# A change to a kernel

A Trainium2 kernel in raw Bass. Each change is traced through the code before it is run; then its result is given, and at the end why.

## The inputs

From the reference program:

~~~python
D_MODEL = 2048
BATCH = 1
SEQ = 256
DEPTH = 1
PLE_DIM = 256
MIX_WIDTH = D_MODEL
LRU_WIDTH = MIX_WIDTH // 2
LRU_BLOCKS = 16
LRU_BLOCK_DIM = LRU_WIDTH // LRU_BLOCKS
CONV_WIDTH = 4
LRU_C = 8.0
HEAD_DIM = 64
N_HEADS = (MIX_WIDTH - LRU_WIDTH) // HEAD_DIM
N_KV = 4
HEADS_PER_KV = N_HEADS // N_KV
KV_W = N_KV * HEAD_DIM
CMP_LEN = 32
CMP_STRIDE = 16
CMP_HIDDEN = 256
SEL_BLOCK = 64
N_SELECT = 16
N_LOCAL_FORCED = 2
WINDOW = 512
Q_BLOCK = 128
SEL_Q_CHUNK = 32
N_BUCKETS = 32
MAX_DISTANCE = 128
D_FF = 4 * D_MODEL
NORM_EPS = 1e-6
NEG_INF = -1e30
FORCE_SCORE = 1e4
IN_SIZES = (LRU_WIDTH, LRU_WIDTH, N_HEADS * HEAD_DIM, KV_W, KV_W, KV_W, KV_W, KV_W, KV_W, 3 * N_HEADS)
IN_DIM = sum(IN_SIZES)
SPLIT_POINTS = tuple(int(v) for v in np.cumsum(IN_SIZES)[:-1])
DEPTH_2 = 2
N_EVEN = (DEPTH_2 + 1) // 2
N_ODD = DEPTH_2 // 2
SB_HEADS = 8
SB_HEAD_DIM = 128
SB_WIDTH = SB_HEADS * SB_HEAD_DIM
SB_BLOCK = 128
GLA_HEADS = 8
GLA_DK = 64
GLA_DV = 128
GLA_GATE_RANK = 16
def setup_inputs(seed=0):
    out = dict(first_inputs(seed))
    for name, value in second_inputs(seed + 1).items():
        if name != "x":
            out[name + "_2"] = value
    return out
def setup_inputs(seed=0):
    import zlib
    import numpy as np
    out = dict(_drawn_inputs(seed))
    spreads = {}
    factors = {'lru_ba': 8.0,
     'lru_bx': 8.0,
     'cmp_pe_k': 4.219,
     'b_gate_2': 2.683,
     'gla_norm_gain_2': 8.0,
     's5_lambda_re_2': 8.0,
     's5_b_re_2': 2.994,
     's5_b_im_2': 3.067,
     's5_c_re_2': 2.982,
     's5_c_im_2': 3.005}
    for name, (base, spread) in spreads.items():
        noise = np.random.default_rng([zlib.crc32(name.encode()), seed]).standard_normal(out[name].shape)
        drawn = base * np.exp(spread * noise) if base else spread * noise
        out[name] = __import__('jax').numpy.asarray(drawn.astype(out[name].dtype))
    for name, factor in factors.items():
        out[name] = (out[name] * factor).astype(out[name].dtype)
    return out
~~~

## The kernel

This version passes the check below. Parts that the changes do not touch are left out, as marked.

~~~python
import numpy as np
import math
from contextlib import ExitStack
import concourse.bass as bass
from concourse import mybir
F32 = mybir.dt.float32
FR = mybir.dt.float32r
ALU = mybir.AluOpType
ACT = mybir.ActivationFunctionType
AX = mybir.AxisListType
P = 128
T = 256
D = 2048
DT = D // P
HALF = 8
EPS = 1e-6
KB = 1024
LT = 8
NH, NG, HD = 16, 4, 64
# ... lines 20 to 42 left out
    at, table = 0, {}
# ... lines 44 to 56 left out
def build(nc, plan, x_t, stream, columns, p_t, lru_w, onehot, rel_bias, toeplitz, sb_mask, gla_masks,
          gate_up, s5_b, s5_c, out):
    PH, NPAIRS = phases(plan)
    sems = {}
    ctx = ExitStack()
    def sem(name):
        if name not in sems:
            sems[name] = ctx.enter_context(nc.semaphore(name))
        return sems[name]
    BASE = 16640
    def at(name, kib, shape, dtype=F32):
        return nc.alloc_sbuf_tensor_at(name, shape, dtype, offset=BASE + int(kib * KB))
    res = at("res", 0, [P, DT, T])
    act = at("act", 16, [P, DT, 2 * T], FR)
    w_raw = at("w_raw", 48, [P, 4, HALF * P])
    w_hi = at("w_hi", 64, [P, 4, HALF * P], FR)
    w_lo = at("w_lo", 80, [P, 4, HALF * P], FR)
    low = at("low", 96, [P, 2, T])
    ev = at("ev", 98, [P, 2, T])
    fv = at("fv", 100, [P, 2, T])
    sg = at("sg", 102, [P, 2, T])
    rms = at("rms", 104, [P, T])
    ssum = at("ssum", 105, [P, T])
    rstd = at("rstd", 106, [P, T])
    cols = at("cols", 107, [P, NCOL])
# ... lines 82 to 87 stand in the diff
    neg_upper = at("neg_upper", 112.25, [P, P])
    A = 112.75
    z = at("z", A, [P, 50, T])
    lru_x = at("lru_x", A + 38, [P, LT, T])
# ... lines 92 to 110 left out
    lru_n = at("lru_n", A + 78, [P, LT, T])
    pt_cmp = at("pt_cmp", A + 46, [NCMP, 2, 2, T])
    stat = at("stat", A + 50, [P, 256])
    bias = at("bias", 16, [P, NH, 384])
# ... lines 115 to 122 stand in the diff
    zs = at("zs", A + 62, [P, 2, 2, 384])
    se = at("se", A + 68, [P, 2, 2, 384])
    sp = at("sp", A + 74, [P, 2, 384])
    sw = at("sw", A + 77, [P, 2, 384])
# ... lines 127 to 165 left out
    def col(name, n=None):
        a, b = COL[name]
        return cols[:, a:b] if n is None else cols[:, a + n:a + n + 1]
    def gain2(layer, which):
        return lambda k: col("norms2", 64 * layer + 16 * which + k)
    bank = [ctx.enter_context(nc.psum_tensor(f"bank{w}", [P, 512], F32)) for w in range(2)]
# ... lines 172 to 188 left out
    NORM = {n: k for k, n in enumerate(order)}
    acts = [n for n in ["in1", "out1", "mlp", "gate", "in2", "out2", "ffn0", "glu", "ffn1"]
            if n in ("mlp", "ffn0", "ffn1") and n in plan
            or n in ("in1", "out1") and "mix1" in plan or n == "gate" and "ple" in plan
            or n in ("in2", "out2") and "mix2" in plan or n == "glu" and "s5" in plan]
    ACTS = {n: k for k, n in enumerate(acts)}
    adds = [n for n in ["post1", "post_mlp", "gate", "post2", "post_ffn0", "post_s5", "post_ffn1"]
            if n in NORM or n == "gate" and "ple" in plan]
    ADDS = {n: DT * (k + 1) for k, n in enumerate(adds)}
    before = {"in1": 0, "mlp": ADDS.get("post1", 0), "gate": ADDS.get("post_mlp", 0),
              "in2": ADDS.get("gate", 0), "ffn0": ADDS.get("post2", 0), "s5": ADDS.get("post_ffn0", 0),
# ... lines 200 to 206 stand in the diff
    SQUARED, n_ = {}, 0
    for name_ in order:
        if not name_.startswith("post"):
            SQUARED[name_] = n_
            n_ += 8 if name_ in ("lru", "nsa") else DT
    YSQ = {name_: k * (2 * (DT - 1) + 1) for k, name_ in enumerate(POSTS)}
    GROUPS, f_no, y_no = [], 0, 0
    for s, sizes, tag in (("mlp", (16,) * FF1_GROUPS, "1_"), ("ffn0", FF2_GROUPS, "2_0_"),
# ... lines 215 to 220 left out
    F_UP2 = min(f0 for (s, g, n, up, down, f0, y0) in GROUPS if s != "mlp")
    half_loaded = [sem(f"half_loaded{q}") for q in range(4)]
    hi_ready, lo_ready = sem("hi_ready"), sem("lo_ready")
    halves_used, low_copied, drained = sem("halves_used"), sem("low_copied"), sem("drained")
    act_hi, act_ready = sem("act_hi"), sem("act_ready")
    squared, y_squares, sum_spread = sem("squared"), sem("y_squares"), sem("sum_spread")
    root_taken, rstd_ready, scaled = sem("root_taken"), sem("rstd_ready"), sem("scaled")
    res_added = sem("res_added")
# ... lines 229 to 235 stand in the diff
    PRIME = 2
    NCONST = 16 * (5 if "mix1" in plan else 2)
    def x_piece(k):
        return sem(f"x_loaded{k // 4}"), 16
    def stream_ready(name):
        return lambda k: (res_added, before[name] - DT + k + 1) if before[name] else x_piece(k)
    def split_pair(i, step, evacuate, last=False):
# ... lines 243 to 250 left out
    def run_phase(eng, name, step, evacuate, unroll=False, behind=None, alone=False, skip=0, tail=None):
        a, b = PH[name]
        a += skip
        end = b == NPAIRS
        if behind:
            looped = LT if a == 0 else 0
            if looped:
                split_pair(0, step, evacuate)
                with eng.Fori(1, looped) as i:
                    split_pair(i, step, evacuate)
            def with_more(i, w):
                (tail if tail and i == b - 1 else evacuate)(i, w)
                behind(2 * (i - a) + w)
            for i in range(a + looped, b):
                split_pair(i, step, with_more, alone and i == b - 1)
            return
        if unroll:
            for i in range(a, b):
                split_pair(i, step, evacuate, i == NPAIRS - 1)
            return
        if a == 0:
            split_pair(0, step, evacuate)
            a = 1
        with eng.Fori(a, b - 1 if end or tail else b) as i:
            split_pair(i, step, evacuate)
        if end or tail:
            split_pair(b - 1, step, tail or evacuate, end)
# ... lines 278 to 287 left out
    def _(sp_eng):
# ... lines 289 to 292 left out
        g0 = PH["glu"][0]
# ... lines 294 to 311 left out
    def _(s):
# ... lines 313 to 321 left out
        def hi(i, q):
            s.wait_ge(half_loaded[q], 16 * (i + 1))
            if not (isinstance(i, int) and i == 0):
                s.wait_ge(halves_used, 4 * i + (q - 3))
            a(w_hi[:, q, :], w_raw[:, q, :], ACT.Copy).then_inc(hi_ready, 1)
        def copy_low(i, w, n=T, src=bank):
            s.wait_ge(halves_used, 4 * i + (2 * w + 2))
            a(low[:, w, 0:n], src[w][:, n:2 * n], ACT.Copy).then_inc(low_copied, 1)
# ... lines 330 to 332 left out
        def norm(name, src, kt, sq_t, width, ready):
            n = NORM[name]
            for k in range(kt if ready else 0):
                s.wait_ge(*ready(k))
                a(sq_t[:, k, :], src[:, k, :], ACT.Square).then_inc(squared, 1)
            s.wait_ge(sum_spread, n + 1)
            a(rms[:, :], m[5][:, 0:T], ACT.Sqrt, bias=eps_col[:, :], scale=1.0 / width).then_inc(root_taken, 1)
        def root(name):
            s.wait_ge(sum_spread, NORM[name] + 1)
            a(rms[:, :], m[5][:, 0:T], ACT.Sqrt, bias=eps_col[:, :], scale=1.0 / D).then_inc(root_taken, 1)
        def root_table():
            a(no_use[:, :], eps_col[:, :], ACT.Sqrt)
# ... lines 345 to 356 left out
        def act_high(name, src, ready):
            for k in range(DT):
                s.wait_ge(*ready(k))
                a(act[:, k, 0:T], src[:, k, :], ACT.Copy).then_inc(act_hi, 1)
        def scaled_ready(name, first=0):
            return lambda k: (scaled, SCALED[name] + k + 1)
# ... lines 363 to 366 left out
        if "mix1" in plan:
# ... lines 368 to 409 left out
            for lo_c, hi_c, off in ((128, 384, 127), (0, 128, 255)):
                src = bass.AP(toeplitz.tensor, off, [[383, P], [384 * P, NH], [1, hi_c - lo_c]])
# ... lines 412 to 462 left out
            for k in range(8):
                s.wait_ge(scaled, SCALED["lru"] + k + 1)
                a(act[:, k, 0:T], lru_n[:, k, :], ACT.Copy).then_inc(act_hi, 1)
            norm("nsa", z[:, 8:16, :], 8, z[:, 24:32, :], LT * P, lambda k: (sem("o_cp"), 8))
            for k in range(8):
                s.wait_ge(scaled, SCALED["nsa"] + k + 1)
                a(act[:, 8 + k, 0:T], z[:, 24 + k, :], ACT.Copy).then_inc(act_hi, 1)
            run_phase(s, "out1", hi, copy_low, tail=low_tail)
        def up1_low(i, w, src=bank):
            copy_low(i, w, src=src)
            s.wait_ge(f_val, 2 * (i - cur[1]) + (w + cur[2] + 1))
            a(fv[:, w, :], fv[:, w, :], ACT.Square).then_inc(sem("f_square"), 1)
            s.wait_ge(sem("f_square"), 2 * (i - cur[1]) + (w + cur[2] + 1))
            a(ffn[:, 2 * (i - cur[1]) + w, 0:T], fv[:, w, :], ACT.Copy).then_inc(f_hi, 1)
        def up2_low(i, w, src=bank):
            copy_low(i, w, src=src)
            if w == 0:
                s.wait_ge(sem("gate_scaled"), (i - cur[1]) + (cur[2] - F_UP2 + 1))
                a(sg[:, 0, :], ev[:, 0, :], ACT.Silu).then_inc(gate_ready, 1)
            else:
                s.wait_ge(f_val, (i - cur[1]) + (cur[2] + 1))
                a(ffn[:, i - cur[1], 0:T], fv[:, 0, :], ACT.Copy).then_inc(f_hi, 1)
        def feed_forward(layer, name, up_low, post, gain):
# ... lines 486 to 491 stand in the diff
                        for w in range(2):
                            up_low(PH[up][0], w, m)
                    run_phase(s, up, hi, up_low, behind=s5_behind if five else None, skip=1 if g == 0 else 0)
                    if g == LAST_GROUP[layer]:
                        root_table()
                    run_phase(s, down, hi, copy_low, behind=s5_behind_down if five else None, alone=five,
                              tail=low_tail if g == LAST_GROUP[layer] else None)
                    if five:
                        s.wait_ge(lo_ready, 4 * PH["glu"][0])
                        s.dma_start(c_raw[:, :, :, :], s5_c).then_inc(sem("c_loaded"), 16)
        cur = [0, 0, 0]
        def s5_behind(u):
            if u == 0:
                if "ffn0" in plan:
                    s.wait_ge(halves_used, 4 * PH["up2_0_2"][0])
                s.dma_start(b_raw[:, :, :, :], s5_b).then_inc(sem("s5_loaded"), 16)
                a(s5t[:, 0, :], col("log_step"), ACT.Exp).then_inc(sem("s5_par"), 1)
# ... lines 509 to 517 left out
        def b_turned(n, dst):
            s.wait_ge(sem("blhs_mm"), n + 1)
            a(dst[:, (n // 4) % 2, 4 * (n % 4):4 * (n % 4) + 4, :], m[n % 4][:, :].rearrange("p (k c) -> p k c", k=4),
              ACT.Copy).then_inc(sem("blhs_cp"), 1)
        def s5_behind_down(u):
            n = u - 8
            if 0 <= n < 8:
# ... lines 525 to 560 stand in the diff
                s.wait_ge(sem("sbv_mm"), n + 1)
                a(sb_v[:, n // 2, 512 * (n % 2):512 * (n % 2) + 512], m[n][:, :], ACT.Copy).then_inc(sem("sbv_cp"), 1)
            def sb_exp(n):
                s.wait_ge(sem("sb_z"), n + 1)
# ... lines 565 to 574 left out
            for n in range(SBH // 2):
# ... lines 576 to 581 left out
                for j in range(2):
                    s.wait_ge(sem("sb_o"), 2 * n + j + 1)
                    a(z[:, 2 * n + j, :], m[4 + j][:, 0:T], ACT.Copy).then_inc(sem("sb_cp"), 1)
# ... lines 585 to 622 left out
        if "s5" in plan:
            norm("s5", res, DT, u5_sq, D, stream_ready("s5"))
            g0 = PH["glu"][0]
# ... lines 626 to 645 left out
            def gelu(b, n):
# ... lines 647 to 649 left out
                for i in range(4):
                    for even in range(2):
                        q0 = 64 * (i % 2) + 32 * even
                        src = (five_a, five_c)[b][2 * n + i // 2][q0:q0 + 32, 0:(k1 - k0) * width].rearrange("p (k c) -> p k c", c=width)
                        if even:
                            first, end, src = 128 * b, 128 * b + 128, src[:, :, 0:64]
                        else:
                            first, end, src = (127, 256, src) if b else (1, 126, src[:, :, 1:64])
# ... lines 658 to 697 left out
    GATES, n_ = {}, 0
    for name_ in PH:
        GATES[name_] = n_
# ... lines 701 to 705 left out
    def _(v):
# ... lines 707 to 712 left out
        def lo(i, q):
            v.wait_ge(hi_ready, 4 * i + (q + 1))
            e.tensor_tensor(w_lo[:, q, :], w_raw[:, q, :], w_hi[:, q, :].bitcast(F32), ALU.subtract).then_inc(lo_ready, 1)
        def drain(i, w, dst, n=T, src=bank):
            v.wait_ge(low_copied, 2 * i + (w + 1))
# ... lines 718 to 724 stand in the diff
            v.wait_ge(rstd_ready, n + 1)
            def scale(k):
                e.scalar_tensor_tensor(y[:, k, :], y[:, k, :], gain(k), rstd[:, :], ALU.mult, ALU.mult).then_inc(y_scaled, 1)
            scale(0)
            for k in range(DT):
                if k + 1 < DT:
                    scale(k + 1)
                v.wait_ge(y_scaled, base + k + 1)
# ... lines 733 to 738 stand in the diff
        def enter_stage(post, post_gain, pre, gain):
            first = PH[FIRST[pre]][0]
            lo(first, 3)
            def low_part(k):
                v.wait_ge(act_hi, DT * ACTS[pre] + k + 1)
                e.scalar_tensor_tensor(act[:, k, T:2 * T], res[:, k, :], gain(k), act[:, k, 0:T].bitcast(F32),
                                       ALU.mult, ALU.subtract).then_inc(act_ready, 1)
# ... lines 746 to 748 left out
            v.wait_ge(root_taken, NORM[pre] + 1)
            e.reciprocal(rms[:, :], rms[:, :]).then_inc(rstd_ready, 1)
            lo(first + 1, 2)
            v.wait_ge(rstd_ready, NORM[pre] + 1)
        def norm(name, src, kt, gain, dst):
            n = NORM[name]
            v.wait_ge(root_taken, n + 1)
            e.reciprocal(rstd[:, :], rms[:, :]).then_inc(rstd_ready, 1)
            v.wait_ge(rstd_ready, n + 1)
            for k in range(kt):
                e.scalar_tensor_tensor(dst[:, k, :], src[:, k, :], gain(k), rstd[:, :],
                                       ALU.mult, ALU.mult).then_inc(scaled, 1)
# ... lines 761 to 765 left out
        def store(name, dst, first=0):
            def evacuate(i, w):
                drain(i, w, dst[:, 2 * (i - PH[name][0]) + w, :])
            return evacuate
        def drain_last(i, dst, add=None):
# ... lines 771 to 912 left out
        def up1(i, w, src=bank):
            drain(i, w, ev[:, w, :], src=src)
            v.wait_ge(drained, 2 * i + (w + 1))
            v.wait_ge(f_ready, 2 * (i - cur[1]) + (w + cur[2] + 1))
            e.scalar_tensor_tensor(fv[:, w, :], ev[:, w, :], 0.0, rms[:, :], ALU.max, ALU.mult).then_inc(f_val, 1)
        def up2(i, w, src=bank):
            drain(i, w, ev[:, w, :], src=src)
            v.wait_ge(drained, 2 * i + (w + 1))
            e.tensor_tensor(ev[:, w, :], ev[:, w, :], rms[:, :], ALU.mult).then_inc(sem(("gate_scaled", "up_scaled")[w]), 1)
            if w == 1:
                v.wait_ge(sem("up_scaled"), (i - cur[1]) + (cur[2] - F_UP2 + 1))
                v.wait_ge(gate_ready, (i - cur[1]) + (cur[4] + 1))
                v.wait_ge(f_ready, (i - cur[1]) + (cur[2] + PRIME))
                e.tensor_tensor(fv[:, 0, :], sg[:, 0, :], ev[:, 1, :], ALU.mult).then_inc(f_val, 1)
        def down_more(i, w):
            v.wait_ge(y_acc, 2 * (i - cur[1]) + (w + cur[3] + 1))
            drain(i, w, ev[:, w, :])
        cur = [0, 0, 0, 0, 0]
        def down_tail(i, w):
# ... lines 932 to 934 left out
            v.wait_ge(y_acc, cur[3] + PRIME)
            drain_last(i, y[:, DT - 1, :], y[:, DT - 1, :])
            square_last()
        cur = [0, 0, 0, 0, 0]
        def feed_forward(layer, name, up_fn, post, post_gain, gain):
            enter_stage(post, post_gain, name, gain)
# ... lines 941 to 946 stand in the diff
                        for w in range(2):
                            up_fn(PH[up][0], w, m)
                    run_phase(v, up, lo, up_fn, behind=s5_behind if five else None, skip=1 if g == 0 else 0)
                    cur[1] = PH[down][0]
                    run_phase(v, down, lo, down_more if g else store(down, y), behind=s5_behind_down if five else None,
                              alone=five, tail=down_tail if g == LAST_GROUP[layer] else None)
        def s5_behind(u):
# ... lines 954 to 957 left out
            if u == 0:
                v.wait_ge(sem("s5_par"), 1)
                e.tensor_tensor(t5(1), t5(0), col("lam_re"), ALU.mult).then_inc(sem("s5_ang"), 1)
# ... lines 961 to 1017 left out
        def bands(q, stage):
            r = q % 2
            dst, c_re, c_im = ((bl_dia, 13, 14), (b_dia, 16, 18))[q // 2]
            for h_ in range(2):
# ... lines 1022 to 1031 left out
                else:
                    v.wait_ge(sem("b_first"), 2 * q + h_ + 1)
                    v.wait_ge(sem("b_second"), 2 * q + h_ + 1)
                    e.tensor_tensor(band, band, b_tmp[pr, :, :], ALU.add if r else ALU.subtract).then_inc(sem("b_done"), 1)
            if stage == 2:
# ... lines 1037 to 1065 stand in the diff
                    v.wait_ge(sem("sb_ex"), 2 * n - 2)
                for j in range(2):
                    v.wait_ge(sem("sb_s"), 2 * n + j + 1)
                    e.scalar_tensor_tensor(zs[:, b, j, :], m[j][:, 0:384], 128 ** -0.5, mask_sb[:, :], ALU.mult, ALU.add).then_inc(sem("sb_zs"), 1)
# ... lines 1070 to 1073 left out
            for k in range(4):
                e.tensor_scalar(gl[:, k, :], bank[k // 2][:, T * (k % 2):T * (k % 2) + T], col("b_gate", k), None, ALU.add).then_inc(sem("gla_gl"), 1)
# ... lines 1076 to 1138 left out
        if "s5" in plan:
# ... lines 1140 to 1207 left out
            def glu(i, w):
                drain(i, w, ev[:, w, :])
                if w == 1:
                    v.wait_ge(drained, 2 * i + 2)
                    v.wait_ge(gate_ready, (i - PH["glu"][0]) + (GATES["glu"] + 1))
                    e.tensor_tensor(y[:, i - PH["glu"][0], :], sg[:, 0, :], ev[:, 1, :], ALU.mult).then_inc(sem("glu_y"), 1)
            def glu_tail(i, w):
                if w == 0:
                    glu(i, w)
                else:
                    drain_last(i, ev[:, 1, :])
                    v.wait_ge(gate_ready, GATES["glu"] + DT)
                    e.tensor_tensor(y[:, DT - 1, :], sg[:, 0, :], ev[:, 1, :], ALU.mult).then_inc(sem("glu_y"), 1)
# ... lines 1221 to 1227 left out
    def _(g):
        e = nc.gpsimd
        e.memset(ones[:, :], 1.0).then_inc(setup, 1)
        e.memset(neg_ones[:, :], -1.0).then_inc(setup, 1)
        e.memset(eps_col[:, :], EPS).then_inc(setup, 1)
        e.memset(ident[:, :], 0.0).then_inc(sem("ident0"), 1)
        g.wait_ge(sem("ident0"), 1)
        e.affine_select(out=ident[:, :], in_=ident[:, :], compare_op=ALU.not_equal, fill=1.0, base=0,
# ... lines 1236 to 1242 stand in the diff
                e.tensor_tensor(act[:, k, T:2 * T], src(k), act[:, k, 0:T].bitcast(F32), ALU.subtract).then_inc(act_ready, 1)
        def s5_zero():
            g.wait_ge(act_ready, DT * (ACTS["ffn0"] + 1))
            e.memset(bl_dia[:, :, :, :], 0.0).then_inc(sem("b_zero"), 1)
        def square_sum(name, begin, ready):
            g.wait_ge(sum_spread, NORM[name])
            e.memset(ssum[:, :], 0.0).then_inc(y_squares, 1)
            for k in range(DT - 1):
# ... lines 1251 to 1253 left out
                e.tensor_tensor(sq[:, k, :], y[:, k, :], y[:, k, :], ALU.mult).then_inc(y_squares, 1)
                g.wait_ge(y_squares, YSQ[name] + 2 * k + 2)
                e.tensor_tensor(ssum[:, :], ssum[:, :], sq[:, k, :], ALU.add).then_inc(y_squares, 1)
        for k in range(0, DT, 4):
            g.wait_ge(*x_piece(k))
        if "mix1" in plan:
# ... lines 1260 to 1263 left out
            square_sum("post1", lambda i, w: None, lambda i, w: (drained, 2 * i + (2 * PH["out1"][0] + w + 1)))
        def feed_forward(layer, name, paired):
            for (s_, gr, n, up, down, f0, y0) in GROUPS:
                if s_ != layer:
                    continue
                def f_low(tile, w):
                    g.wait_ge(f_hi, f0 + 1 + tile)
                    e.tensor_tensor(ffn[:, tile, T:2 * T], fv[:, w, :], ffn[:, tile, 0:T].bitcast(F32), ALU.subtract).then_inc(f_ready, 1)
# ... lines 1272 to 1280 left out
                def accumulate(i, w):
                    g.wait_ge(drained, 2 * i + (2 * PH[down][0] + w + 1))
                    e.tensor_tensor(y[:, 2 * i + w, :], y[:, 2 * i + w, :], ev[:, w, :], ALU.add).then_inc(y_acc, 1)
                if name == "ffn0" and gr == 2:
                    g.wait_ge(halves_used, 4 * PH[down][0])
                    e.memset(b_dia[:, :, :, :], 0.0).then_inc(sem("b_zero"), 1)
                if gr == LAST_GROUP[layer]:
                    square_sum("post_" + name, accumulate, lambda i, w: (y_acc, 2 * i + (PRIME + y0 + w + 1)))
                elif gr:
                    with g.Fori(0, DT // 2) as i:
                        for w in range(2):
                            accumulate(i, w)
# ... lines 1293 to 1308 stand in the diff
                size = 2 << l
                if l >= 2:
                    g.wait_ge(sem("lv_exp"), l - 1)
                cv = cum[:, :, :].rearrange("p k t -> p (k t)").rearrange("p (n b) -> p n b", b=size)
                e.tensor_tensor((dif, dif1)[l % 2][:, :].rearrange("p (n b) -> p n b", b=size), cv,
                                cv[:, :, size // 2 - 1:size // 2].to_broadcast([P, 1024 // size, size]), ALU.subtract).then_inc(sem("lv_sub"), 1)
            act_low("out2", lambda k: z[:, k, :], range(8))
            g.wait_ge(sem("lv_done"), 2 * LEVELS)
            g.wait_ge(sem("gn_si"), 1)
            def gate(k):
                g.wait_ge(sem("gn_o"), k + 1)
                e.tensor_tensor(z[:, 8 + k, :], z[:, 8 + k, :], z[:, 40 + k, :], ALU.mult).then_inc(sem("gn_y"), 1)
# ... lines 1321 to 1333 left out
            square_sum("post2", lambda i, w: None, lambda i, w: (drained, 2 * i + (2 * PH["out2"][0] + w + 1)))
# ... lines 1335 to 1347 left out
    def _(pe):
        mm = nc.tensor.matmul
        def unit(i, w, x, kt, n=T, tile_ready=None, two_back=False):
            if two_back:
                pe.wait_ge(drained, 2 * (i - 1) + (w - 1))
            elif not (isinstance(i, int) and i == 0):
                pe.wait_ge(drained, 2 * i + (w - 1))
            hk = kt // 2
            for h in range(2):
                q = 2 * w + h
                pe.wait_ge(lo_ready, 4 * i + (q + 1))
                for k in range(hk):
                    wt = slice(k * P, (k + 1) * P)
                    if tile_ready:
                        pe.wait_ge(*tile_ready(h * hk + k))
                    mm(bank[w][:, 0:2 * n], w_hi[:, q, wt], x(h * hk + k, 0, 2 * n), start=(h == 0 and k == 0), stop=False)
                for k in range(hk):
                    wt = slice(k * P, (k + 1) * P)
# ... lines 1366 to 1373 stand in the diff
                if k == DT - 1:
                    last.then_inc(sum_spread, 1)
            for h in range(2):
                pe.wait_ge(lo_ready, 4 * i + 3 + h)
                for k8 in range(HALF):
                    k = HALF * h + k8
                    wt = slice(k8 * P, k8 * P + P)
                    pe.wait_ge(act_ready, DT * ACTS[pre] + k + 1)
                    for w in range(2):
                        mm(m[w][:, :], w_hi[:, 2 * w + h, wt], act[:, k, :], start=(k == 0), stop=False)
                    for w in range(2):
# ... lines 1385 to 1397 stand in the diff
                    for w in range(2):
                        unit(i, w, x, kt)
                return
            unit(start, 0, x, kt, tile_ready=tile_ready)
            if behind and start:
                behind(0)
            unit(start, 1, x, kt)
            if behind and start:
                behind(1)
            looped = end if not behind else LT if start == 0 else start + 1
            if looped > start + 1:
                with pe.Fori(start + 1, looped) as i:
                    for w in range(2):
                        unit(i, w, x, kt)
            for i in range(looped, end):
                for w in range(2):
                    unit(i, w, x, kt)
                    behind(2 * (i - start) + w)
        x_act = lambda k, a_, b_: act[:, k, a_:b_]
# ... lines 1417 to 1434 left out
        def norm(name, squares=None, kt=DT):
            if squares is None:
                pe.wait_ge(y_squares, YSQ[name] + 2 * (DT - 1) + 1)
                mm(m[5][:, 0:T], ones[:, :], ssum[:, :], start=True, stop=False)
                pe.wait_ge(last_square, POSTS.index(name) + 1)
                mm(m[5][:, 0:T], ones[:, :], sq[:, DT - 1, :], start=False, stop=True).then_inc(sum_spread, 1)
                return
            for k in range(kt):
                pe.wait_ge(squared, SQUARED[name] + k + 1)
                last = mm(m[5][:, 0:T], ones[:, :], squares[:, k, :], start=(k == 0), stop=(k == kt - 1))
            last.then_inc(sum_spread, 1)
        def act_tile(name):
            return lambda k: (act_ready, DT * ACTS[name] + k + 1)
        pe.wait_ge(setup, 5)
        pe.wait_ge(consts, NCONST)
        if "mix1" in plan:
# ... lines 1451 to 1546 left out
            pe.wait_ge(root_taken, NORM["lru"] + 1)
# ... lines 1548 to 1557 left out
            norm("nsa", z[:, 24:32, :], 8)
            gemm("out1", x_act, 16, act_tile("out1"))
            norm("post1")
        def feed_forward(layer, name):
            for (s_, g_, n, up, down, f0, y0) in GROUPS:
                if s_ != layer:
                    continue
# ... lines 1565 to 1596 stand in the diff
                                               z[:, 16 + 4 * (n % 2) + k, 128 * (n // 2):128 * (n // 2) + 128], ident[:, :])
                last.then_inc(sem("sbv_mm"), 1)
            pe.wait_ge(sem("mix2_loaded"), 32)
            for k in range(4):
                last = mm(bank[k // 2][:, T * (k % 2):T * (k % 2) + T], w_gu[:, 128 * k:128 * k + 128], z[0:16, 48, :], start=True, stop=True)
            last.then_inc(sem("gl_mm"), 1)
            pe.wait_ge(sem("sbv_cp"), 4)
            def sb_scores(n):
                for j in range(2):
# ... lines 1606 to 1609 left out
                    mm(m[j][:, T:384], z[:, 8 + h, 128:T], z[:, h, 128:T], start=True, stop=True).then_inc(sem("sb_s"), 1)
            sb_scores(0)
            for n in range(SBH // 2):
# ... lines 1613 to 1615 left out
                for j in range(2):
# ... lines 1617 to 1620 left out
                    mm(m[2 + j][:, T:384], neg_upper[:, :], sp[:, j, T:384], start=True, stop=True).then_inc(sem("sb_u"), 1)
# ... lines 1622 to 1630 left out
            def gla_scores(it):
# ... lines 1632 to 1647 left out
                for n in range(2 if r == 2 else 4):
                    o = m[2 + it % 2][:, 128 * n:128 * n + 128]
                    if r == 0 and n < 2:
                        src = z[:, 32 + h, 128 * n:128 * n + 128]
                    else:
                        src = v_first[:, it % 2, n, :]
                    last = nc.tensor.transpose(o, src, ident[:, :])
                last.then_inc(sem("gv_mm"), 1)
            def gla_results(it):
# ... lines 1657 to 1662 left out
                for n in range(2 if r == 2 else 4):
                    if r == 0 and n < 2:
                        dst = o[:, 128 * n:128 * n + 128]
                    else:
                        dst = tokens(o[:, 0:T], 2 << (4 * r + n - 2), True)
# ... lines 1668 to 1684 left out
        if "s5" in plan:
# ... lines 1686 to 1695 left out
            def inputs(b):
                for rnd in range(4):
                    dst = (five_a, five_b)[rnd % 2]
# ... lines 1699 to 1716 left out
            def outputs(b):
# ... lines 1718 to 1724 left out
                for kt in range(DT):
# ... lines 1726 to 1731 left out
                    dst, per = (five_c, 7) if b else (five_a, 8)
# ... lines 1733 to 1766 left out
def weight_stream(plan, w):
# ... lines 1768 to 1770 left out
        at = table[name][0] * 4
# ... lines 1772 to 1790 left out
    if "ple" in plan:
        pj = tiles(w["proj"])
        put("proj", pj.reshape(2, 8, P, 2, P).transpose(0, 2, 1, 3, 4).reshape(2, P, 16, P))
        put("gate", tiles(w["gate"]))
# ... lines 1795 to 1822 left out
def kernel(plan=PLAN, **inputs):
# ... lines 1824 to 1863 left out
    lru = np.stack([a["lru_wa"][0], a["lru_wx"][0]]).reshape(2, LT, 2, HD, HD).transpose(2, 3, 0, 1, 4).reshape(P, 2, LT, HD)
# ... lines 1865 to 1880 left out
    args["toeplitz"] = nc.dram_tensor("toeplitz", (NH, P, 384), F32, kind="Internal").ap()
    out = nc.dram_tensor("out", (D, T), F32, kind="ExternalOutput").ap()
    build(nc, plan, out=out, **args)
    r = run(nc, [arrays], core_ids=[0])
    return np.ascontiguousarray(r.results[0]["out"].T)[None]
~~~

## The check

Each version is built for the chip and then run in the instruction-level simulator with its race detector on. The run must end, and the outputs must be finite and agree with the reference within bounds. A version can fail by a data race, a semaphore race, a deadlock, NaN or inf, wrong values, a read of memory that it has not written, or a refusal by the build. The simulator fills memory that was never written with NaN and refuses most reads of bytes that still belong to an earlier tile.

## Change 1, to the kernel above

~~~diff
--- before.py
+++ after.py
@@ -82,6 +82,7 @@
     eps_col = at("eps_col", 110.5625, [P, 1])
     lru_c = at("lru_c", 110.59375, [P, LT])
     no_use = at("no_use", 110.65625, [P, 1])
+    counted = at("counted", 110.6875, [P, 2])
     ident = at("ident", 110.75, [P, P])
     ones = at("ones", 111.25, [P, P])
     neg_ones = at("neg_ones", 111.75, [P, P])
@@ -115,8 +116,10 @@
     ffn = at("ffn", A, [P, DT, 2 * T], FR)
     y = at("y", A + 38, [P, DT, T])
     sq = at("sq", A + 54, [P, DT, T])
-    p_in = at("p_in", A + 70, [P, 2, T])
-    p_s = at("p_s", A + 72, [P, 2, 2 * T], FR)
+    pj = at("pj", A, [P, DT, T])
+    act_g = at("act_g", A + 54, [P, DT, 2 * T], FR)
+    p_s = at("p_s", A + 86, [P, 2, 2 * T], FR)
+    p_in = at("p_in", A + 90, [P, 2, T])
     mask_sb = at("mask_sb", A + 50, [P, 384])
     w_gu = at("w_gu", A + 52, [16, 512])
     sb_v = at("sb_v", A + 54, [P, 2, 1024])
@@ -200,7 +203,7 @@
               "ffn1": ADDS.get("post_s5", 0)}
     SCALED, n_ = {}, 0
     for name_ in order:
-        if name_ in ("in1", "lru", "nsa", "in2", "s5"):
+        if name_ in ("in1", "lru", "nsa", "s5"):
             SCALED[name_] = n_
             n_ += 8 if name_ in ("lru", "nsa") else DT
     POSTS = [n for n in order if n.startswith("post")]
@@ -229,7 +232,7 @@
     f_val, f_hi, f_ready, y_acc = sem("f_val"), sem("f_hi"), sem("f_ready"), sem("y_acc")
     gate_ready = sem("gate_ready")
     y_scaled, last_square = sem("y_scaled"), sem("last_square")
-    FIRST = {"mlp": "up1_0", "ffn0": "up2_0_0", "ffn1": "up2_1_0"}
+    FIRST = {"gate": "gate", "mlp": "up1_0", "ffn0": "up2_0_0", "ffn1": "up2_1_0"}
     LAST_GROUP = {"mlp": FF1_GROUPS - 1, "ffn0": len(FF2_GROUPS) - 1, "ffn1": len(FF2_GROUPS) - 1}
     scan_step = [sem(f"scan_step{h}") for h in range(2)]
     consts, setup = sem("consts"), sem("setup")
@@ -486,6 +489,11 @@
             enter_stage(post, name, gain)
             for (s_, g, n, up, down, f0, y0) in GROUPS:
                 if s_ == layer:
+                    if layer == "mlp" and g == 0:
+                        s.dma_start(p_in[:, :, :], p_t.rearrange("(k p) t -> p k t", p=P)).then_inc(sem("p_loaded"), 16)
+                    if layer == "mlp" and g == 1:
+                        s.wait_ge(sem("p_loaded"), 16)
+                        a(p_s[:, :, 0:T], p_in[:, :, :], ACT.Copy).then_inc(sem("p_hi"), 1)
                     cur[:] = [n, PH[up][0], f0]
                     five = s_ == "ffn0" and g == 2
                     if g == 0:
@@ -525,36 +533,62 @@
                 b_turned(8 + n, b_lhs)
         if "mlp" in plan:
             feed_forward("mlp", "mlp", up1_low, "post1", lambda k: col("norm_mlp_pre", k))
-            root("post_mlp")
         if "ple" in plan:
-            s.dma_start(p_in[:, :, :], p_t.rearrange("(k p) t -> p k t", p=P)).then_inc(sem("p_loaded"), 16)
-            s.wait_ge(sem("p_loaded"), 16)
-            a(p_s[:, :, 0:T], p_in[:, :, :], ACT.Copy).then_inc(sem("p_hi"), 1)
-            act_high("gate", res, stream_ready("gate"))
-            i0 = PH["proj"][0]
+            i0, g0 = PH["proj"][0], PH["gate"][0]
             hi(i0, 3)
-            for mt in range(DT):
+            def keep_proj(mt):
                 if mt % 4 == 3:
                     s.wait_ge(halves_used, 4 * i0 + mt // 4 + 1)
                 else:
                     s.wait_ge(sem("proj_mm"), mt + 1 - mt // 4)
-                a(low[:, mt % 2, :], bank[mt % 2][:, T:2 * T], ACT.Copy).then_inc(low_copied if mt % 8 == 7 else sem("proj_low"), 1)
+                a(pj[:, mt, :], m[2 + mt % 3][:, 0:T], ACT.Copy).then_inc(sem("proj_cp"), 1)
+                if mt % 4 == 3:
+                    hi(g0, mt // 4)
+            keep_proj(0)
+            keep_proj(1)
+            root("post_mlp")
+            a(counted[:, 0:1], eps_col[:, :], ACT.Copy).then_inc(low_copied, 2)
+            for k in range(DT):
+                if k + 2 < DT:
+                    keep_proj(k + 2)
+                s.wait_ge(res_added, before["gate"] - DT + k + 1)
+                a(act_g[:, k, 0:T], res[:, k, :], ACT.Copy).then_inc(act_hi, 1)
             for q in range(3):
-                hi(i0 + 1, q)
-            def gate_low(i, w):
-                copy_low(i, w)
+                hi(g0 + 1, q)
+            def gate_low(i, w, src=bank):
+                copy_low(i, w, src=src)
                 s.wait_ge(drained, 2 * i + (w + 1))
-                s.wait_ge(sem("ple_used"), 2 * (i - PH["gate"][0]) + (w + 1))
+                u = 2 * (i - g0) + w
+                if u >= 2:
+                    s.wait_ge(sem("ple_gated"), u - 1)
                 a(sg[:, w, :], ev[:, w, :], ACT.Sigmoid).then_inc(gate_ready, 1)
-            run_phase(s, "gate", hi, gate_low)
+            def next_high(k):
+                s.wait_ge(res_added, before["in2"] - DT + k + 1)
+                a(act[:, k, 0:T], res[:, k, :], ACT.Copy, scale=gain2(0, 0)(k)).then_inc(act_hi, 1)
+                a(y[:, k, :], res[:, k, :], ACT.Square).then_inc(squared, 1)
+            def gate_behind(u):
+                if u >= 2:
+                    next_high(u - 2)
+            for w in range(2):
+                gate_low(g0, w, m)
+                gate_behind(w)
+            run_phase(s, "gate", hi, gate_low, behind=lambda u: gate_behind(u + 2), skip=1)
+            root_table()
+            next_high(DT - 2)
+            next_high(DT - 1)
         if "mix2" in plan:
-            s.wait_ge(res_added, before["in2"]) if before["in2"] else None
+            a2 = PH["in2"][0]
+            hi(a2, 3)
+            hi(a2 + 1, 0)
+            root("in2")
             s.dma_start(mask_sb[:, :], sb_mask[:, 0:384]).then_inc(sem("mix2_loaded"), 16)
             s.dma_start(w_gu[:, :], gate_up).then_inc(sem("mix2_loaded"), 16)
-            norm("in2", res, DT, sq, D, stream_ready("in2"))
-            act_high("in2", sq, scaled_ready("in2"))
-            run_phase(s, "in2", hi, copy_low)
-            s.wait_ge(drained, 2 * PH["in2"][1])
+            copy_low(a2, 0)
+            hi(a2 + 1, 1)
+            hi(a2 + 1, 2)
+            copy_low(a2, 1)
+            run_phase(s, "in2", hi, copy_low, skip=1)
+            s.wait_ge(sem("z_ready"), 50)
             s.dma_start(masks[:, :, :], gla_masks).then_inc(sem("masks_loaded"), 16)
             a(z[:, 40:48, :], z[:, 40:48, :], ACT.Silu).then_inc(sem("gn_si"), 1)
             for n in range(4):
@@ -718,7 +752,7 @@
             e.tensor_tensor(dst, src[w][:, 0:n], low[:, w, 0:n], ALU.add).then_inc(drained, 1)
         def square_last():
             e.tensor_tensor(sq[:, DT - 1, :], y[:, DT - 1, :], y[:, DT - 1, :], ALU.mult).then_inc(last_square, 1)
-        def add_residual(post, gain, low_part=None):
+        def add_residual(post, gain, low_part=None, between=None):
             n, base = NORM[post], DT * POSTS.index(post)
             v.wait_ge(root_taken, n + 1)
             e.reciprocal(rstd[:, :], rms[:, :]).then_inc(rstd_ready, 1)
@@ -733,6 +767,8 @@
                 e.tensor_tensor(res[:, k, :], res[:, k, :], y[:, k, :], ALU.add).then_inc(res_added, 1)
                 if low_part and k >= 2:
                     low_part(k - 2)
+                if between:
+                    between(k)
             if low_part:
                 low_part(DT - 2)
                 low_part(DT - 1)
@@ -941,6 +977,9 @@
             for (s_, g, n, up, down, f0, y0) in GROUPS:
                 if s_ == layer:
                     v.wait_ge(y_acc, PRIME + y0)
+                    if layer == "mlp" and g == 1:
+                        v.wait_ge(sem("p_hi"), 1)
+                        e.tensor_tensor(p_s[:, :, T:2 * T], p_in[:, :, :], p_s[:, :, 0:T].bitcast(F32), ALU.subtract).then_inc(sem("p_ready"), 1)
                     cur[:] = [n, PH[up][0], f0, y0, GATES[up]]
                     five = s_ == "ffn0" and g == 2
                     if g == 0:
@@ -1037,29 +1076,61 @@
                 v.wait_ge(sem("b_done"), 2 * q + 2)
         if "mlp" in plan:
             feed_forward("mlp", "mlp", up1, "post1", lambda k: col("norm_mix_post", k), lambda k: col("norm_mlp_pre", k))
-            add_residual("post_mlp", lambda k: col("norm_mlp_post", k))
         if "ple" in plan:
-            v.wait_ge(sem("p_hi"), 1)
-            e.tensor_tensor(p_s[:, :, T:2 * T], p_in[:, :, :], p_s[:, :, 0:T].bitcast(F32), ALU.subtract).then_inc(sem("p_ready"), 1)
-            i0 = PH["proj"][0]
+            i0, g0 = PH["proj"][0], PH["gate"][0]
             lo(i0, 3)
-            for mt in range(DT):
-                if mt % 8 == 7:
-                    v.wait_ge(low_copied, 2 * i0 + mt // 8 + 1)
-                else:
-                    v.wait_ge(sem("proj_low"), mt + 1 - mt // 8)
-                e.tensor_tensor(y[:, mt, :], bank[mt % 2][:, 0:T], low[:, mt % 2, :],
-                                ALU.add).then_inc(drained if mt % 8 == 7 else sem("proj_y"), 1)
+            e.memset(counted[:, 1:2], 0.0).then_inc(drained, 2)
+            def gate_part(k):
+                v.wait_ge(act_hi, DT * ACTS["gate"] + k + 1)
+                e.tensor_tensor(act_g[:, k, T:2 * T], res[:, k, :], act_g[:, k, 0:T].bitcast(F32), ALU.subtract).then_inc(act_ready, 1)
+            def gate_weights(k):
+                if k in (3, 6, 9, 12):
+                    lo(g0, k // 3 - 1)
+            add_residual("post_mlp", lambda k: col("norm_mlp_post", k), gate_part, gate_weights)
             for q in range(3):
-                lo(i0 + 1, q)
-            def gate(i, w):
+                lo(g0 + 1, q)
+            def gate(i, w, src=bank):
+                drain(i, w, ev[:, w, :], src=src)
+            def next_low(k):
+                v.wait_ge(act_hi, DT * ACTS["in2"] + k + 1)
+                e.scalar_tensor_tensor(act[:, k, T:2 * T], res[:, k, :], gain2(0, 0)(k), act[:, k, 0:T].bitcast(F32),
+                                       ALU.mult, ALU.subtract).then_inc(act_ready, 1)
+            def add_gated(u):
+                v.wait_ge(gate_ready, GATES["gate"] + u + 1)
+                v.wait_ge(sem("proj_cp"), DT)
+                e.tensor_tensor(pj[:, u, :], pj[:, u, :], sg[:, u % 2, :], ALU.mult).then_inc(sem("ple_gated"), 1)
+                v.wait_ge(sem("ple_gated"), u + 1)
+                e.tensor_tensor(res[:, u, :], res[:, u, :], pj[:, u, :], ALU.add).then_inc(res_added, 1)
+            def gate_behind(u):
+                if u >= 1:
+                    add_gated(u - 1)
+                if u >= 3:
+                    next_low(u - 3)
+            for w in range(2):
+                gate(g0, w, m)
+                gate_behind(w)
+            run_phase(v, "gate", lo, gate, behind=lambda u: gate_behind(u + 2), skip=1)
+            add_gated(DT - 1)
+            for k in range(DT - 3, DT):
+                next_low(k)
+        if "mix2" in plan:
+            def scaled_z(i, w):
                 drain(i, w, ev[:, w, :])
-            run_phase(v, "gate", lo, gate)
-        if "mix2" in plan:
-            norm("in2", res, DT, gain2(0, 0), sq)
-            run_phase(v, "in2", lo, store("in2", z))
+                v.wait_ge(drained, 2 * i + (w + 1))
+                e.tensor_tensor(z[:, 2 * (i - PH["in2"][0]) + w, :], ev[:, w, :], rms[:, :], ALU.mult).then_inc(sem("z_ready"), 1)
+            a2 = PH["in2"][0]
+            lo(a2, 3)
+            lo(a2 + 1, 0)
+            v.wait_ge(root_taken, NORM["in2"] + 1)
+            e.reciprocal(rms[:, :], rms[:, :]).then_inc(rstd_ready, 1)
+            v.wait_ge(rstd_ready, NORM["in2"] + 1)
+            scaled_z(a2, 0)
+            lo(a2 + 1, 1)
+            lo(a2 + 1, 2)
+            scaled_z(a2, 1)
+            run_phase(v, "in2", lo, scaled_z, skip=1)
             v.wait_ge(sem("mix2_loaded"), 32)
-            v.wait_ge(drained, 2 * PH["in2"][1])
+            v.wait_ge(sem("z_ready"), 50)
             def sb_logits(n):
                 b = n % 2
                 if n >= 2:
@@ -1236,7 +1307,6 @@
                         pattern=[[-1, P]], channel_multiplier=1).then_inc(setup, 1)
         e.memset(fv[:, 0, 0:2], 0.0).then_inc(f_ready, PRIME)
         e.memset(fv[:, 0, 2:4], 0.0).then_inc(y_acc, PRIME)
-        e.memset(fv[:, 0, 4:6], 0.0).then_inc(sem("ple_used"), PRIME)
         def act_low(name, src, tiles_=range(DT)):
             for k in tiles_:
                 g.wait_ge(act_hi, DT * ACTS[name] + k + 1)
@@ -1293,16 +1363,15 @@
         if "mlp" in plan:
             feed_forward("mlp", "mlp", False)
         if "ple" in plan:
-            act_low("gate", lambda k: res[:, k, :])
-            with g.Fori(0, DT // 2) as i:
-                for w in range(2):
-                    g.wait_ge(gate_ready, 2 * i + (GATES["gate"] + w + 1))
-                    e.tensor_tensor(y[:, 2 * i + w, :], y[:, 2 * i + w, :], sg[:, w, :], ALU.mult).then_inc(sem("ple_used"), 1)
-                    g.wait_ge(sem("ple_used"), 2 * i + (PRIME + w + 1))
-                    e.tensor_tensor(res[:, 2 * i + w, :], res[:, 2 * i + w, :], y[:, 2 * i + w, :], ALU.add).then_inc(res_added, 1)
+            g.wait_ge(sem("proj_cp"), DT)
+            g.wait_ge(sum_spread, NORM["post_mlp"] + 1)
+            e.memset(ssum[:, :], 0.0).then_inc(sem("in2_sum"), 1)
+            for k in range(DT - 1):
+                g.wait_ge(squared, SQUARED["in2"] + k + 1)
+                g.wait_ge(sem("in2_sum"), k + 1)
+                e.tensor_tensor(ssum[:, :], ssum[:, :], y[:, k, :], ALU.add).then_inc(sem("in2_sum"), 1)
         if "mix2" in plan:
-            act_low("in2", lambda k: sq[:, k, :])
-            g.wait_ge(drained, 2 * PH["in2"][1])
+            g.wait_ge(sem("z_ready"), 50)
             e.memset(one_row[:, :], 1.0).then_inc(sem("one_row"), 1)
             g.wait_ge(sem("gla_cum"), 4)
             for l in range(LEVELS):
@@ -1366,8 +1435,8 @@
                     last = mm(bank[w][:, n:2 * n], w_lo[:, q, wt], x(h * hk + k, 0, n), start=False,
                               stop=(h == 1 and k == hk - 1))
                 last.then_inc(halves_used, 1)
-        def first_pair(pre):
-            i, n = PH[FIRST[pre]][0], NORM[pre]
+        def first_pair(pre, act=act, squares=True):
+            i = PH[FIRST[pre]][0]
             def add_square(k):
                 pe.wait_ge(squared, SQUARED[pre] + k + 1)
                 last = mm(m[5][:, 0:T], ones[:, :], y[:, k, :], start=(k == 0), stop=(k == DT - 1))
@@ -1385,13 +1454,25 @@
                         last = mm(m[w][:, T:2 * T], w_lo[:, 2 * w + h, wt], act[:, k, 0:T], start=False, stop=(k == DT - 1))
                     if k8 == HALF - 1:
                         last.then_inc(halves_used, 1 + 2 * h)
-                    if k:
+                    if k and squares:
                         add_square(k - 1)
-            add_square(DT - 1)
-        def gemm(name, x, kt, tile_ready, behind=None, entered=None):
+            if squares:
+                add_square(DT - 1)
+        def gemm(name, x, kt, tile_ready, behind=None, entered=None, after_first=None):
             start, end = PH[name]
+            if after_first:
+                unit(start, 0, x, kt, tile_ready=tile_ready)
+                after_first()
+                unit(start, 1, x, kt)
+                with pe.Fori(start + 1, end) as i:
+                    for w in range(2):
+                        unit(i, w, x, kt)
+                return
             if entered:
-                first_pair(entered)
+                if entered == "gate":
+                    first_pair(entered, act_g, False)
+                else:
+                    first_pair(entered)
                 for w in range(2):
                     unit(start + 1, w, x, kt, two_back=True)
                 with pe.Fori(start + 2, end) as i:
@@ -1565,32 +1646,36 @@
                 five = s_ == "ffn0" and g_ == 2
                 gemm(up, x_act, 16, act_tile(name), behind=s5_behind if five else None, entered=name if g_ == 0 else None)
                 gemm(down, x_ffn, n, lambda k: (f_ready, PRIME + f0 + k + 1), behind=s5_behind_down if five else None)
-            norm("post_" + name)
+            if name != "mlp":
+                norm("post_" + name)
         if "mlp" in plan:
             feed_forward("mlp", "mlp")
         if "ple" in plan:
             pe.wait_ge(sem("p_ready"), 1)
             i0 = PH["proj"][0]
-            if i0:
-                pe.wait_ge(drained, 2 * i0)
             for mt in range(DT):
                 q = mt // 4
+                if mt == 2:
+                    norm("post_mlp")
                 pe.wait_ge(lo_ready, 4 * i0 + q + 1)
-                if mt >= 2:
-                    if (mt - 2) % 8 == 7:
-                        pe.wait_ge(drained, 2 * i0 + 1)
-                    else:
-                        pe.wait_ge(sem("proj_y"), mt - 1 - (mt >= 9))
+                if mt >= 3:
+                    pe.wait_ge(sem("proj_cp"), mt - 2)
+                dst = m[2 + mt % 3][:, 0:T]
                 for k in range(2):
                     wt = slice((2 * (mt % 4) + k) * P, (2 * (mt % 4) + k + 1) * P)
-                    mm(bank[mt % 2][:, :], w_hi[:, q, wt], p_s[:, k, :], start=(k == 0), stop=False)
-                    last = mm(bank[mt % 2][:, T:2 * T], w_lo[:, q, wt], p_s[:, k, 0:T], start=False, stop=(k == 1))
+                    mm(dst, w_hi[:, q, wt], p_s[:, k, 0:T], start=(k == 0), stop=False)
+                    mm(dst, w_hi[:, q, wt], p_s[:, k, T:2 * T], start=False, stop=False)
+                    last = mm(dst, w_lo[:, q, wt], p_s[:, k, 0:T], start=False, stop=(k == 1))
                 last.then_inc(halves_used if mt % 4 == 3 else sem("proj_mm"), 1)
-            gemm("gate", x_act, 16, act_tile("gate"))
+            gemm("gate", lambda k, a_, b_: act_g[:, k, a_:b_], 16, act_tile("gate"), entered="gate")
         if "mix2" in plan:
-            norm("in2", sq)
-            gemm("in2", x_act, 16, act_tile("in2"))
-            pe.wait_ge(drained, 2 * PH["in2"][1])
+            def in2_norm():
+                pe.wait_ge(sem("in2_sum"), DT)
+                mm(m[5][:, 0:T], ones[:, :], ssum[:, :], start=True, stop=False)
+                pe.wait_ge(squared, SQUARED["in2"] + DT)
+                mm(m[5][:, 0:T], ones[:, :], y[:, DT - 1, :], start=False, stop=True).then_inc(sum_spread, 1)
+            gemm("in2", x_act, 16, act_tile("in2"), after_first=in2_norm)
+            pe.wait_ge(sem("z_ready"), 50)
             for n in range(4):
                 for k in range(4):
                     last = nc.tensor.transpose(m[n][:, 128 * k:128 * k + 128],
~~~

### Trace

1. Hunks in order.
- `counted` [P,2] is new at 110.6875 KiB.
- `pj` is at A (over `ffn`), `act_g` at A+54 (over `sq`), `p_s` at A+86, `p_in` at A+90.
- `SCALED` loses in2, and `FIRST` gains gate.
- Scalar: the p load and its high part move into mlp groups 0 and 1. `keep_proj` copies banks m[2..4] to `pj`. Gate's first pair is in m[0..1]. `next_high` writes `act` and `y`. in2 becomes a split first pair.
- Vector: `p_ready` moves, `add_residual` gains `between`, `add_gated` takes over Pool's work, and `scaled_z` uses a new semaphore `z_ready`.
- Pool: `ple_used` and two `act_low` calls go, and an in2 sum into `ssum` arrives.
- PE: `first_pair` takes a buffer, `gemm` gains `after_first`, proj uses m[2..4], and `norm("post_mlp")` runs inside proj.

2. Space. `counted` covers 8 bytes from 110.6875; `no_use` ends before it and `ident` starts 64 bytes after it. `act_g` is 32 KiB, A+54 to A+86; `p_s` is 4 KiB, to A+90; `p_in` is 2 KiB, to A+92 = 204.75 KiB. In bytes: 16640 + 204.75·1024 = 226304, against 224·1024 = 229376. It fits.

3. p path. Does the load hit live data? It is issued after scalar's `enter_stage` for mlp, whose norm consumes post1, so mix1 has been read by then. `s.wait_ge(sem("p_loaded"), 16)` precedes the copy, Vector waits `p_hi`, and PE waits `p_ready`. D_FF of 8192 is 64 tiles, so group 1 exists. Neither wait depends on the other engine's later work.

4. `pj` over `ffn`. The first `pj` write waits `proj_mm` 1. PE finishes matmuls in order by the Trainium skill's TensorE page, so all down matmuls reading `ffn` are done. `proj_mm` counts: mt=4 waits 5-1=4, and the increments at 0,1,2,4 make 4. mt=3 waits `halves_used` 4·i0+1. Both agree.

5. proj banks. mt=3 reuses m[2] and waits `proj_cp` 1; mt=15 waits 13, the copy of mt=12. Each tile starts with `start=(k == 0)` and adds six products in the same 256 columns, so no second open group shares the bank. m[5] carries the norm alone.

6. Could proj and post_mlp wait on each other? PE does mt 0 and 1, then the norm, then the rest. Scalar does `keep_proj(0)`, `keep_proj(1)`, then `root`, so the orders agree. Vector has `lo(i0,3)` before `add_residual`. `hi(g0,q)` sits in `keep_proj(4q+3)`, at loop trips 1, 5, 9, 13. Vector calls `lo(g0,q)` after adds 3, 6, 9, 12. The tightest is q=3: scalar's trip 13 needs `res_added` through tile 12, and `between(12)` runs after that add. No cycle.

7. Weights. `hi(g0,q)` waits `halves_used` 4·i0+q+1, exactly the quarter just consumed. `hi(g0+1,0)` waits 4·g0+1, given after h=0, the only user of quarter 0; q=1 and 2 wait for the +3. `w_lo` follows through `hi_ready`.

8. Replaced counts. proj used to give 2 to `low_copied` and 2 to `drained`; now `counted` gives 2 at once on each, on the same engines. `drain(g0,0)` waits `low_copied` 2·g0+1, met only by the real copy. `two_back` at g0+1 waits `drained` 2·g0-1 and 2·g0, met at the memset; the last drain from `bank` precedes it on Vector. Can the memset pass earlier drains? The skill's PSUM page states the Vector queue is strict FIFO, and no waiter mixes two engines' increments of `drained`. Closed.

9. `act_g` over `sq`. The first high write waits `res_added`, which follows `root_taken`, hence `sum_spread`, hence PE's read of `sq[:, DT - 1]` and Pool's earlier sums. The low part waits `act_hi`. Tiles 0–13 come in the loop, 14 and 15 after. `first_pair` waits `act_ready` per tile, now incremented by Vector only for this stage.

10. Gate loop. u=0: scalar copies low, Vector drains into `ev[0]`, sigmoid fills `sg[0]`. u=2: scalar waits `ple_gated` 1, so `sg[0]` has been read. Vector's `add_gated(1)`, before the drain of u=3, waits the sigmoid of u=1, so `ev[1]` is free. `low[w]` for g0+1 is not covered by `two_back`; scalar's `s.wait_ge(drained, 2 * i + (w + 1))` in the preceding pair covers it. Last: behind(15) does `add_gated(14)` and `next_low(12)`; the tail does 15 and 13–15. Scalar's behind reaches `next_high(13)`, then 14 and 15. Scalar's `next_high(u-2)` needs `add_gated(u-2)`, done in Vector's step u-1. No cycle.

11. Vector's own hazards: `pj` is read after `v.wait_ge(sem("ple_gated"), u + 1)`. `res[k]` in `next_low` is ordered through `act_hi`, which scalar gives after waiting `res_added`. `act` is free, since gate reads `act_g`. `Copy` with a [P,1] scale is legal by the skill's ScalarE page, which admits pointer scales.

12. in2 sum. `y[k]` gets the square after `res_added` for gate, so post_mlp's reads are done. Pool: memset 1 plus 15 adds = 16 = `DT`, each add waiting the previous. The memset of `ssum` waits post_mlp's `sum_spread`. PE adds tile 15 separately. `squared`, `sum_spread`, `root_taken` and `rstd_ready` each advance by their old amounts; `scaled` drops with `SCALED`. m[5] was read by `root("post_mlp")`, ordered through `act_ready`.

13. in2 start. PE: unit w=0, norm, unit w=1. Scalar's `hi(a2+1,0)` waits `halves_used` 4·a2+1, given before the norm. `copy_low(a2,1)` needs `lo(a2,3)`, which Vector issues before waiting for the root. `hi(a2+1,2)` needs 4·a2+3, from unit w=1. No cycle. The body of `split_pair` is left out; the skip form matches the mlp's use.

14. Overlays by `z`, `mask_sb`, `w_gu`. z tiles 38–49 cover `y[0..11]`; the masks cover `y[12..15]`. Could a DMA land under Pool's or PE's read? Scalar issues both after `root("in2")`, which waits the `sum_spread` following `in2_sum` 16 and the `y[15]` matmul. `z` writes wait `root_taken`. `pj` under z tiles 0–15 is read before the last `res_added`.

15. Values. `act` holds res·gain in two parts, and the reciprocal root is applied per token column in `scaled_z`: algebraically the old norm. Readers now wait `z_ready` 50, equal to z's 50 tiles, after every drain.

16. No fault is found. The riskiest new access is the mask DMA over squares in `y`, closed by `root("in2")` waiting on the sum. What remains is the unseen `split_pair` and stream code. The forecast is a pass.

Verdict before the run: it passes the check (chance of passing: 86 in 100).

### Result

The version passed the check. It also gave the right result on a Trainium2 chip.

## Why change 1 passed

A near version failed with a semaphore race:

~~~text
SemaphoreRace: DVE (I-5072) increments semaphore 108:drained from 188 to 189 and is not ordered after PE (I-13464)'s wait for it >= 187, which can be met by Pool (I-9114) (incremented it to 188) and also by this update: on hardware the wait may pass after either.
~~~

From that version to this one:

~~~diff
--- before.py
+++ after.py
@@ -548,4 +548,5 @@
             keep_proj(1)
             root("post_mlp")
+            a(counted[:, 0:1], eps_col[:, :], ACT.Copy).then_inc(low_copied, 2)
             for k in range(DT):
                 if k + 2 < DT:
@@ -577,11 +578,10 @@
             next_high(DT - 1)
         if "mix2" in plan:
-            s.wait_ge(res_added, before["in2"]) if before["in2"] else None
-            s.dma_start(mask_sb[:, :], sb_mask[:, 0:384]).then_inc(sem("mix2_loaded"), 16)
-            s.dma_start(w_gu[:, :], gate_up).then_inc(sem("mix2_loaded"), 16)
             a2 = PH["in2"][0]
             hi(a2, 3)
             hi(a2 + 1, 0)
             root("in2")
+            s.dma_start(mask_sb[:, :], sb_mask[:, 0:384]).then_inc(sem("mix2_loaded"), 16)
+            s.dma_start(w_gu[:, :], gate_up).then_inc(sem("mix2_loaded"), 16)
             copy_low(a2, 0)
             hi(a2 + 1, 1)
@@ -1080,4 +1080,5 @@
             i0, g0 = PH["proj"][0], PH["gate"][0]
             lo(i0, 3)
+            e.memset(counted[:, 1:2], 0.0).then_inc(drained, 2)
             def gate_part(k):
                 v.wait_ge(act_hi, DT * ACTS["gate"] + k + 1)
@@ -1364,6 +1365,4 @@
         if "ple" in plan:
             g.wait_ge(sem("proj_cp"), DT)
-            e.memset(counted[:, 0:1], 0.0).then_inc(low_copied, 2)
-            e.memset(counted[:, 1:2], 0.0).then_inc(drained, 2)
             g.wait_ge(sum_spread, NORM["post_mlp"] + 1)
             e.memset(ssum[:, :], 0.0).then_inc(sem("in2_sum"), 1)
~~~

The weakest place is the count bridge that replaces proj's old two increments on `drained` and `low_copied`. Gate's second pair enters with `pe.wait_ge(drained, 2 * (i - 1) + (w - 1))`. The message gives 187 for that wait, so g0 is 94 and the bridge runs from 186 to 188.

Here the bridge is Vector's own `e.memset(counted[:, 1:2], 0.0).then_inc(drained, 2)`, issued before gate's first drain. That drain is the step from 188 to 189. One engine therefore makes both increments in queue order, and the memset always meets 187 and 188 first. Scalar's `a(counted[:, 0:1], eps_col[:, :], ACT.Copy).then_inc(low_copied, 2)` likewise precedes scalar's own `copy_low`.

In the near version Pool made both bridges after `g.wait_ge(sem("proj_cp"), DT)`, and nothing ordered its memset against Vector's drain. Its message names exactly this: Pool raised `drained` to 188, and the DVE update from 188 to 189 could also meet PE's wait. `low_copied` was bridged by Pool there too; the message does not name it.

The deciding rule, that an increment which can also meet a wait in place of the one that it counted must be ordered after that wait, comes from the message. That the Vector and Scalar queues are strict FIFO is stated by the Trainium skill's PSUM page.

The trace in hindsight. Step 8 decided it: it found the two bridges "on the same engines" and asked whether "the memset pass earlier drains", closing with the FIFO queue and "no waiter mixes two engines' increments", for `drained` the very property the near version lacked. Recounted with g0 = 94, its waits 2·g0-1 and 2·g0 are 187 and 188, both met by the memset.

Step 13 rests on the left-out body of `split_pair`; step 5 uses the left-out bank list `m`. The pass settles both doubts for this build. Step 16 ranked the mask DMA as riskiest; its ordering through `root("in2")` holds. The diff shows that the near version issued those DMAs before that root, but the shown message concerns only the bridge.

To carry over. When a change replaces a stage's semaphore increments with one dummy compute instruction to keep later counts true, check that it sits on the engine that makes the next increments of that semaphore, also on compute instructions, ahead of them, or that those increments are otherwise ordered after it or after the waits that count it.
